# A change to a kernel

A Trainium2 kernel in Tile. Each change is traced through the code before it is run; then its result is given, and at the end why.

## The inputs

From the reference program:

~~~python
D_MODEL = 1024
BATCH = 1
SEQ = 256
DEPTH = 2
N_MEM = 256
HEAD_DIM = 64
ROPE_THETA = 500000.0
ROPE_FRACTION = 4
RMS_EPS = 1e-6
NEG_INF = -1e30
TINY = 1e-20
DSA_HEADS = 8
DSA_IDX_HEADS = 8
DSA_IDX_DIM = 32
DSA_TOPK = 256
DSA_QBLOCK = 128
MOBA_HEADS = 8
MOBA_BLOCK = 256
MOBA_TOPK = 3
MOBA_QBLOCK = 32
NSA_HEADS = 16
NSA_GROUPS = 4
NSA_CMP_LEN = 32
NSA_CMP_STRIDE = 16
NSA_SEL_LEN = 64
NSA_SEL_TOPK = 16
NSA_WINDOW = 512
NSA_QBLOCK = 32
NSA_FORCE = 1e4
MEM_HEADS = 4
MEM_HEAD_DIM = 128
D_FF = ((8 * D_MODEL + 3 * 256 - 1) // (3 * 256)) * 256
AB_SIZES = (DSA_HEADS * HEAD_DIM, HEAD_DIM, HEAD_DIM, DSA_IDX_HEADS * DSA_IDX_DIM, DSA_IDX_DIM, DSA_IDX_HEADS, MOBA_HEADS * HEAD_DIM, MOBA_HEADS * HEAD_DIM, MOBA_HEADS * HEAD_DIM)
AB_WIDTH = sum(AB_SIZES)
AB_MIX_WIDTH = (DSA_HEADS + MOBA_HEADS) * HEAD_DIM
C_SIZES = (NSA_HEADS * HEAD_DIM,) + (NSA_GROUPS * HEAD_DIM,) * 6 + (NSA_HEADS * 3,)
C_WIDTH = sum(C_SIZES)
C_MIX_WIDTH = NSA_HEADS * HEAD_DIM
def setup_inputs(seed=0):
    out = dict(first_inputs(seed))
    for name, value in second_inputs(seed + 1).items():
        if name != "x":
            out[name + "_2"] = value
    return out
def setup_inputs(seed=0):
    import zlib
    import numpy as np
    out = dict(_drawn_inputs(seed))
    spreads = {}
    factors = {'norm_mem': 8.0,
     'norm_mem_src': 8.0,
     'dsa_q_norm': 8.0,
     'dsa_k_norm': 8.0,
     'moba_q_norm': 8.0,
     'moba_k_norm': 6.549,
     'nsa_q_norm': 8.0,
     'nsa_kcmp_norm': 8.0,
     'nsa_ksel_norm': 8.0,
     'nsa_kwin_norm': 8.0,
     'nsa_cmp_pos_k': 8.0,
     'mem_q_norm': 8.0,
     'mem_k_norm': 8.0,
     'norm1_g_2': 3.481,
     'pool_scale_2': 8.0,
     'conv_b_2': 14.545,
     'rg_b_r_2': 44.74,
     'rg_b_i_2': 64.0,
     'norm2_g_2': 12.571,
     'router_group_b_2': 28.091,
     'router_expert_b_2': 44.747,
     'norm_f_g_2': 8.164}
    for name, (base, spread) in spreads.items():
        noise = np.random.default_rng([zlib.crc32(name.encode()), seed]).standard_normal(out[name].shape)
        drawn = base * np.exp(spread * noise) if base else spread * noise
        out[name] = jnp.asarray(drawn.astype(out[name].dtype))
    for name, factor in factors.items():
        out[name] = (out[name] * factor).astype(out[name].dtype)
    return out
~~~

## The kernel

This version passes the check below. Parts that the changes do not touch are left out, as marked.

~~~python
import numpy as np
from contextlib import ExitStack
import concourse.bass as bass
import concourse.tile as tile
from concourse import mybir
FT = mybir.dt.float32
FR = mybir.dt.float32r
BF = mybir.dt.bfloat16
I32 = mybir.dt.int32
AF = mybir.ActivationFunctionType
OP = mybir.AluOpType
AX = mybir.AxisListType
S = 256
D = 1024
KT = 8
EPS = 1e-6
NEG = -1e30
SENT = -3e38
# ... lines 19 to 33 left out
    def __init__(self, t):
        self.t = t
    def __getitem__(self, ix):
        p, k, c = ix
        h = self.t[0].shape[1]
        return self.t[k // h][p, k % h, c]
# ... lines 40 to 46 stand in the diff
        self.tc, self.a, self.out, self.plan, self.stop = tc, a, out, plan, stop
        self.nc = tc.nc
        self.dry = plan is None
        self.order = []
        self.n_get = 0
        self.n_dma = 0
        self.n_split = 0
        self.free = 0
# ... lines 55 to 60 left out
        if not self.dry:
            self.first_raw = next((j for j, (_, sp) in enumerate(plan) if not sp), len(plan))
    def wsrc(self, key):
        name, idx, r0, nk, c0, nc_ = key
        w = self.a[name]
        for i in idx:
            w = w[i]
        return w[r0:r0 + nk * 128, c0:c0 + nc_].rearrange("(k p) n -> p k n", p=128)
    def _dma(self, j):
        key = self.plan[j][0]
        nk, n = key[3], key[5]
        pool = self.raw if self.n0 is None or (j - self.n0) % (self.RAW + self.RAW2) >= self.RAW2 else self.raw2
        t = pool.tile([128, nk, n], FT, tag="raw", name=f"raw{j}")
        self.nc.sync.dma_start(t, self.wsrc(key))
        self.rawt[j] = t
    def _split(self, j, half):
# ... lines 77 to 81 left out
        nk, n = key[3], key[5]
        h = nk // 2
        raw = self.rawt[j][:, half * h:(half + 1) * h, :]
# ... lines 85 to 87 left out
        self.nc.vector.tensor_tensor(lo, raw, hi, op=OP.subtract)
# ... lines 89 to 94 left out
    def wget(self, name, idx, r0, nk, c0, n, split=True):
        key = (name, tuple(idx), r0, nk, c0, n)
        if self.dry:
            self.order.append((key, split))
            return (NULL, NULL) if split else NULL
        i = self.n_get
        assert self.plan[i] == (key, split), (i, self.plan[i], key)
        self.n_get += 1
        self.free = max(self.free, i - 1)
        self.prefetch(2 * i + 1 + self.AHEAD)
        return self.spl.pop(i)
# ... lines 106 to 128 left out
        self.raw2 = pool
# ... lines 130 to 166 left out
    def run(self, gen):
        for c in gen:
            self.tick(c)
    def bank(self, name="b"):
        return self.ps.tile([128, 512], FT, tag="b", name=name)
    def mm(self, out, lhsT, rhs, start, stop):
        self.nc.tensor.matmul(out, lhsT, rhs, start=start, stop=stop, skip_group_check=True)
    def mm3(self, out, xh, xl, wh, wl, start, stop):
        self.mm(out, xh, wh, start, False)
        self.mm(out, xh, wl, False, False)
        self.mm(out, xl, wh, False, stop)
    def bcast_load(self, dst, src_row, n):
        self.nc.sync.dma_start(dst, bass.AP(tensor=src_row.tensor, offset=src_row.offset, ap=[[0, 128], [1, n]])
                                 if not self.dry else NULL)
    def small_load(self, dst, src):
        self.nc.sync.dma_start(dst, src)
    def rstd(self, dst, ss, width, n):
# ... lines 184 to 198 stand in the diff
                V.tensor_tensor(o[:, hs], xf[t][:, hs], gain[:, hs], op=OP.mult)
            for h in range(2):
                hs = slice(512 * h, 512 * h + 512)
                V.tensor_scalar(o[:, hs], o[:, hs], rs[:, t:t + 1], None, op0=OP.mult)
            xs.append(o)
        return xs
    def split_T(self, xs, name, mid=None, dst=None):
        nc = self.nc
        if dst:
            hi, lo = dst
        else:
            hi = self.xt.tile([128, KT, S], FR, tag="xth", name=name + "h")
            lo = self.xt.tile([128, KT, S], FR, tag="xtl", name=name + "l")
        for t in range(2):
            for h in range(2):
                b = self.bank("xT")
                for k in range(4):
                    kk = h * 4 + k
                    nc.tensor.transpose(b[:, k * 128:(k + 1) * 128], xs[t][:, kk * 128:(kk + 1) * 128], self.ident)
                bv = b.rearrange("p (k n) -> p k n", k=4)
                dh = hi[:, 4 * h:4 * h + 4, t * 128:(t + 1) * 128]
                nc.scalar.activation(dh, bv, AF.Copy)
                nc.vector.tensor_tensor(lo[:, 4 * h:4 * h + 4, t * 128:(t + 1) * 128], bv, dh, op=OP.subtract)
            if t == 0 and mid:
                mid((hi, lo))
        return hi, lo
    def proj_x(self, xT, name, idx, c0, n, epi, nk=4):
        hi, lo = xT
        banks = [self.bank("pj0"), self.bank("pj1")]
        for c in range(KT // nk):
            wh, wl = self.wget(name, idx, c * nk * 128, nk, c0, n)
            for t in range(2):
                ts_ = slice(t * 128, (t + 1) * 128)
                for k in range(nk):
                    kk = c * nk + k
# ... lines 234 to 237 left out
    def first_proj(self, xs, hname, name, idx, c0, n, epi):
        w = [self.wget(name, idx, c * 512, 4, c0, n) for c in range(2)]
        def one(xT, t):
            ts_ = slice(t * 128, (t + 1) * 128)
# ... lines 242 to 247 left out
        xT = self.split_T(xs, hname, lambda xT: one(xT, 0))
        one(xT, 1)
        return xT
    def new_y(self):
        return [[self.bank("y"), self.bank("y")], [self.bank("y"), self.bank("y")]]
    def outp(self, y, xh, xl, name, idx, r0, nk, start, stop, ts=(0, 1), hold=None):
        if hold:
            wh, wl = hold[0]
        else:
            wh, wl = self.wget(name, idx, r0, nk, 0, D)
            if hold is not None:
                hold.append((wh, wl))
        for t in ts:
            ts_ = slice(t * 128, (t + 1) * 128)
            for h in range(2):
                hs = slice(h * 512, (h + 1) * 512)
                for k in range(nk):
                    self.mm3(y[t][h], xh(k)[:, ts_], xl(k)[:, ts_], wh[:, k, hs], wl[:, k, hs],
                             start and k == 0, stop and k == nk - 1)
                    yield 3 * 512 / 2400.0
# ... lines 268 to 275 left out
    def head_norm(self, srcs, nh, dh, gain, dst):
        nc = self.nc
        ss = self.sm.tile([128, 2, 16], FT, tag="hss", name="hss", bufs=2)
        n = nh * dh
        hv = lambda a: a.rearrange("p (h d) -> p h d", h=nh)
        for t in range(len(srcs)):
            scr = self.wk.tile([128, 512], FT, tag="hsc", name="hsc", bufs=1)
# ... lines 283 to 320 left out
    def fr(self, b):
        return b if self.dry else b.bitcast(FR)
# ... lines 323 to 353 left out
    def consts(self):
        nc, a, cp, V = self.nc, self.a, self.cp, self.nc.vector
        self.x = cp.tile([128, 2, D + 1], FT, name="x")
        self.xr = [self.x[:, t, :] for t in range(2)]
        nc.sync.dma_start(self.x[:, 0, :D], a["x"][0][0:128, :])
        self.g0 = self.gain_row("norm_mix", 0)
        nc.sync.dma_start(self.x[:, 1, :D], a["x"][0][128:256, :])
        pi_ = cp.tile([128, 2], I32, name="pi_")
        nc.scalar.dma_start(pi_, a["positions"].rearrange("b (t p) -> p (b t)", p=128))
        hp = self.hp = cp.tile([128, 1024], FT, name="hp")
        src = a["head_gains"]
        nc.scalar.dma_start(hp, bass.AP(tensor=src.tensor, offset=src.offset, ap=[[0, 128], [1, 1024]]) if not self.dry else NULL)
        self.preload()
        V.memset(self.x[:, :, D:], 0.032)
        self.mhalf = cp.tile([128, 16], FT, name="mhalf")
        V.memset(self.mhalf, -0.5)
        jp = self.jp = cp.tile([128, 128], I32, name="jp")
        nc.gpsimd.iota(jp, pattern=[[1, 128]], base=0, channel_multiplier=-1)
        self.ident = cp.tile([128, 128], FT, name="ident")
        V.tensor_scalar(self.ident, jp, 0.0, None, op0=OP.is_equal)
        self.identb = cp.tile([128, 128], BF, name="identb")
        V.tensor_scalar(self.identb, jp, 0.0, None, op0=OP.is_equal)
        self.identr = cp.tile([128, 128], FR, name="identr")
        V.tensor_copy(self.identr, self.ident)
        self.diag01 = cp.tile([128, 128], FT, name="diag01")
        V.tensor_scalar(self.diag01, jp, 0.0, None, op0=OP.is_le)
        self.caus1 = cp.tile([128, 256], FT, name="caus1")
        V.memset(self.caus1[:, :128], 0.0)
        self.diagf = self.caus1[:, 128:]
        V.tensor_scalar(self.diagf, jp, 0.0, NEG, op0=OP.is_gt, op1=OP.mult)
        self.diagb = cp.tile([128, 128], BF, name="diagb")
        V.tensor_copy(self.diagb, self.diagf)
# ... lines 386 to 392 stand in the diff
          "nsa_ksel_norm", "nsa_kwin_norm")
    def hgain(self, n):
        i = self.HG.index(n)
        return self.hp[:, 64 * i:64 * i + 64]
    TS = {"ks": "ka", "kw": "kb", "qn": "qa"}
    def tables(self, which):
        V, cp = self.nc.vector, self.tp
        cs, sn = self.cs, self.sn
        def tab(name, g, o=0, hf=8):
            C = cp.tile([128, 2, 2 * hf], FT, tag=f"rC{self.TS.get(name, name)}", name=f"rC{name}")
            Sg = cp.tile([128, 2, 2 * hf], FT, tag=f"rS{self.TS.get(name, name)}", name=f"rS{name}")
            gb = lambda c: g[:, None, c:c + hf].to_broadcast([128, 2, hf])
            c_, s_ = cs[:, :, o:o + hf], sn[:, :, o:o + hf]
            if g is None:
# ... lines 407 to 415 left out
            self.rt[name] = (C, Sg)
        def kgain(name, q, k, keep=16):
            g = cp.tile([128, 64], FT, tag=f"g{self.TS.get(name, name)}", name=f"g{name}")
# ... lines 419 to 439 left out
        g = self.gp.tile([128, D], FT, tag="gain", name="gain")
        self.bcast_load(g, src, D)
        return g
    def rope_base(self, pi_):
        nc, cp, V = self.nc, self.cp, self.nc.vector
        NF = 12
# ... lines 446 to 448 left out
        fr = cp.tile([128, NF], FT, name="fr")
# ... lines 450 to 459 left out
        V.tensor_scalar(k, k, MAGIC, None, op0=OP.subtract)
# ... lines 461 to 470 left out
        V.tensor_tensor(k, k, r, op=OP.min)
# ... lines 472 to 497 left out
    def mixer_ab(self):
        nc, at = self.nc, self.at
        xs = self.norm_tok(self.xr, self.g0)
# ... lines 501 to 525 left out
        xT = self.first_proj(xs, "h0", "ab_w_in", (0,), 512, 424, epi_idx)
# ... lines 527 to 532 left out
                tmp = self.wk.tile([128, D + 1], FT, tag="xs", name="qktmp", bufs=3)[:, :D].rearrange("p (t n) -> p t n", t=2)
# ... lines 534 to 559 left out
        for t in (1, 0):
            N = 256 if t else 128
# ... lines 562 to 566 left out
                rl = self.wk.tile([128, D + 1], FT, tag="scr", name="rl", bufs=1)
# ... lines 568 to 575 left out
        for r in range(8):
            for t in range(2):
                m8 = mx[:, 2 * r + t, :]
# ... lines 579 to 590 left out
        class Unit:
# ... lines 592 to 594 left out
            def s(u):
# ... lines 596 to 615 left out
                u.nm = K.sm.tile([128, 2], FT, tag="nm", name="nm", bufs=4)
                u.sm = K.sm.tile([128, 2], FT, tag="se", name="se", bufs=4)
# ... lines 618 to 636 left out
            def c(u):
# ... lines 638 to 641 left out
                for k in range(2):
                    for w in (u0[0], u):
                        es = slice(64 * w.e, 64 * w.e + 64)
# ... lines 645 to 667 left out
    def mixer_nsa(self):
        nc, at, K, F, done = self.nc, self.at, self, self.fillers, self.done
        self.tables("nsa")
        xs = self.norm_tok(self.xr, self.gain_row("norm_mix", 1))
# ... lines 672 to 678 left out
        nc.gpsimd.iota(ip, pattern=[[-128, 2], [0, 2], [16, 15]], base=31, channel_multiplier=-1)
        nc.vector.tensor_scalar(cmpb, ip, 0.0, NEG, op0=OP.is_gt, op1=OP.mult)
# ... lines 681 to 692 left out
        def cmp_gen(j):
            s = "kv"[j]
            if True:
                wd = [self.wk.tile([128, D + 1], FT, tag="xs", name="w1d", bufs=3)[:, :D].rearrange("p (l e) -> p l e", e=64)
                      for _ in range(2)]
# ... lines 698 to 709 left out
                xg = self.wk.tile([128, D + 1], FT, tag="scr", name="xg", bufs=1)[:, :960].rearrange("p (l g n) -> p l g n", l=32, g=2)
# ... lines 711 to 786 left out
                tmp = self.wk.tile([128, D + 1], FT, tag="xs", name="nqt", bufs=3)[:, :D].rearrange("p (t n) -> p t n", t=2)
# ... lines 788 to 806 left out
        xT = self.first_proj(xs, "h1", "nsa_w_in", (0,), 0, 512, q0_epi)
        xh, xl = xT
# ... lines 809 to 855 left out
        class Unit:
# ... lines 857 to 859 left out
            def s(u):
# ... lines 861 to 863 left out
                N = 256 if t else 128
# ... lines 865 to 871 left out
                u.nm = K.sm.tile([128, 2], FT, tag="nm", name="nm", bufs=4)
# ... lines 873 to 884 left out
                    PTs[u.h] = K.wk.tile([128, D + 1], FT, tag="xs", name="PT", bufs=3)[:, :768].rearrange("p (r n) -> p r n", r=2)
# ... lines 886 to 947 left out
        V = self.nc.vector
        ms = []
        for t in range(2):
            m = self.wk.tile([128, D + 1], FT, tag="xs", name="memx", bufs=3)
# ... lines 952 to 955 left out
    def mem_kv(self, i):
        nc, mp, V = self.nc, self.mp, self.nc.vector
# ... lines 958 to 964 left out
        def piece(c):
            wh, wl = self.wget("mem_w_kv", (i,), 0, 8, 256 * c, 256)
            b = self.bank("kv")
            for t in range(2):
                ts_ = slice(t * 128, (t + 1) * 128)
# ... lines 970 to 973 left out
            bs = [b[:, t * 256:(t + 1) * 256] for t in range(2)]
# ... lines 975 to 990 left out
    def mem_attn(self, i):
        nc, at, K = self.nc, self.at, self
        xs = self.norm_tok(self.xr, self.gain_row("norm_mem", i))
# ... lines 994 to 1011 left out
        hold = [[], []]
        class Unit:
            def __init__(u, h, t):
                u.h, u.t = h, t
            def s(u):
# ... lines 1017 to 1020 left out
                u.nm = K.sm.tile([128, 2], FT, tag="nm", name="nm", bufs=4)
                u.sm = K.sm.tile([128, 2], FT, tag="se", name="se", bufs=4)
# ... lines 1023 to 1035 left out
            def c(u):
                ts_ = slice(u.t * 128, (u.t + 1) * 128)
# ... lines 1038 to 1052 left out
    def ffn(self, i):
        nc, at = self.nc, self.at
        g = self.gain_row("norm_ffn", i)
        xs = self.norm_tok(self.xr, g)
        xh, xl = self.split_T(xs, "hf")
# ... lines 1058 to 1060 left out
        for j in range(NG):
            if True:
                bs = [self.bank("gu"), self.bank("gu")]
# ... lines 1064 to 1080 left out
            if j == NG - 1:
                two = (prev, cur)
                hold = [[], []]
# ... lines 1084 to 1093 left out
    def block2(self):
        nc, at, wk = self.nc, self.at, self.wk
        xs = self.norm_tok(self.xr, self.gain_row("norm1_g_2", 0))
# ... lines 1097 to 1100 left out
        rw = at.tile([128, 2, 8, 64], FT, name="rw")
# ... lines 1102 to 1105 left out
        V = nc.vector
        V.tensor_scalar(s0, lam, -1.0, None, op0=OP.mult)
        V.tensor_tensor(s1, s0, lam, op=OP.min)
        nc.scalar.activation(s1, s1, AF.Exp)
        V.tensor_scalar(s2, s1, 2.0, None, op0=OP.add)
        V.reciprocal(s2, s2)
        V.tensor_tensor(s1, s1, s2, op=OP.mult)
        V.tensor_tensor(s2, s1, s1, op=OP.mult)
# ... lines 1114 to 1117 left out
        V.tensor_tensor(s3, s3, s1, op=OP.mult)
        V.tensor_scalar(s0, s0, 0.0, None, op0=OP.max)
        V.scalar_tensor_tensor(s0, s3, 2.0, s0, op0=OP.mult, op1=OP.add)
        V.tensor_scalar(s1, s0, 8.0, None, op0=OP.mult)
# ... lines 1122 to 1124 left out
        nc.gpsimd.iota(ic, pattern=[[0, 4], [1, 16]], base=1, channel_multiplier=0, allow_small_or_imprecise_dtypes=True)
# ... lines 1126 to 1128 left out
        xh, xl = self.split_T(xs, "hz")
        def wst(name, c0, nk, epi, mh=None, ml=None, per=2):
# ... lines 1131 to 1154 left out
        def gates(c):
            for m in (2 * c, 2 * c + 1):
                b = self.bank("rg")
                for j in range(2):
                    for e in range(2):
                        es = slice(64 * e, 64 * e + 64)
# ... lines 1161 to 1173 left out
        u = w4(wk.tile([128, D + 1], FT, tag="xs", name="pu", bufs=3))
# ... lines 1175 to 1184 left out
        V.tensor_tensor(flat(i_), flat(i_), flat(xc), op=OP.mult)
        V.tensor_tensor(flat(a2), flat(r_), flat(r_), op=OP.mult)
        V.scalar_tensor_tensor(flat(T_), flat(a2), 1.0, flat(T_), op0=OP.add, op1=OP.mult)
        nc.scalar.activation(flat(T_), flat(T_), AF.Sqrt)
        V.tensor_tensor(flat(T_), flat(T_), flat(i_), op=OP.mult)
# ... lines 1190 to 1192 left out
        A = w4(wk.tile([128, D + 1], FT, tag="xs", name="pA", bufs=3))
        B = w4(wk.tile([128, D + 1], FT, tag="scr", name="pB", bufs=1))
# ... lines 1195 to 1217 left out
        def act_evac(dst, fn):
            def mk(c):
                def epi(q, b):
                    nc.scalar.activation(dst[:, 2 * c:2 * c + 2, :], v2(b), fn)
# ... lines 1222 to 1229 left out
        V.tensor_tensor(flat(hs), flat(hs), flat(gate), op=OP.mult)
        nc.scalar.activation(flat(yh), flat(hs), AF.Copy)
        V.tensor_tensor(flat(yl), flat(hs), flat(yh), op=OP.subtract)
# ... lines 1233 to 1241 left out
        mg = at.tile([128, 8, S], FT, tag="T", name="mg")
        for c in range(2):
            def epi(q, b, c=c):
                o = slice(4 * c + 2 * q, 4 * c + 2 * q + 2)
                V.tensor_tensor(mg[:, o, :], ga[:, o, :], v2(b), op=OP.mult)
            wst("proj_a_2", 512 * c, 4, epi, yah, yal, per=4)
# ... lines 1248 to 1255 stand in the diff
                    V.tensor_tensor(t, gb[:, o, :], v2(b), op=OP.mult)
                    V.tensor_tensor(mg[:, o, :], mg[:, o, :], t, op=OP.add)
# ... lines 1258 to 1385 stand in the diff
                b = self.bank("xg")
                for kk in range(2):
                    k = 2 * k2 + kk
# ... lines 1389 to 1395 stand in the diff
                if k2 % 2:
                    V.tensor_copy(xg[:, 2 * k2:2 * k2 + 2, :], ov)
# ... lines 1398 to 1413 stand in the diff
                    w = [self.wget(nm, (0, e0 + e), 512 * c, 4, 0, 512, split=False) for e in range(2)]
                    for k in range(4):
                        for e in range(2):
                            self.mm(o[es[e], :], xg[:, 4 * c + k, sl[e]], w[e][:, k, :], c == 0 and k == 0, c == 1 and k == 3)
            hg = mo.tile([128, 512], FT, tag="hg", name="hg", bufs=2)
# ... lines 1419 to 1458 stand in the diff
        rv = nc.values_load(cnti[0:1, 0:1], min_val=0, max_val=S)
# ... lines 1460 to 1476 stand in the diff
                    bs = [self.bank("og"), self.bank("og")]
                    for c in range(4):
                        w = ow().rearrange("p (k n) -> p k n", k=2)
                        nc.sync.dma_start(w, self.wsrc((nm, (0, e), 256 * c, 2, 0, 512)))
                        for k in range(2):
                            for t in range(2):
# ... lines 1483 to 1489 stand in the diff
                    V.tensor_tensor(hg, hg, res[1][t], op=OP.mult)
                    b = self.bank("oT")
                    for k in range(4):
                        nc.tensor.transpose(b[:, k * 128:(k + 1) * 128], hg[:, k * 128:(k + 1) * 128], self.ident)
                    V.tensor_copy(hT[:, t, :], b)
                ys = self.new_y()
                for c in range(4):
                    w = ow()
                    nc.sync.dma_start(w, self.wsrc(("exp_w_down_2", (0, e), 128 * c, 1, 0, D))[:, 0, :])
                    for t in range(2):
                        for h in range(2):
                            self.mm(ys[t][h], hT[:, t, c * 128:(c + 1) * 128], w[:, h * 512:(h + 1) * 512], c == 0, c == 3)
                for t in range(2):
                    for h in range(2):
                        xv = self.x[:, t, h * 512:(h + 1) * 512]
                        V.scalar_tensor_tensor(xv, ys[t][h], cov[:, t, e:e + 1], xv, op0=OP.mult, op1=OP.add)
    def emit(self):
        tc = self.tc
        self.done = set()
        P = lambda name, **k: tc.tile_pool(name=name, **k)
        with ExitStack() as ctx:
            E = ctx.enter_context
            self.cp = E(P("cp", bufs=1))
            self.sm = E(P("sm", bufs=2))
            self.gp = E(P("gp", bufs=1))
# ... lines 1515 to 1518 left out
            if not self.front(P):
                for t in range(2):
                    self.nc.sync.dma_start(self.out[0][t * 128:(t + 1) * 128, :], self.x[:, t, :D])
                return
            with P("mo", bufs=1, reuse_waits="tile") as self.at, P("raw2", bufs=self.RAW2, reuse_waits="tile") as raw2:
                self.open_raw2(raw2)
                self.moe()
    def front(self, P):
        with P("wk", bufs=2) as self.wk, P("xt", bufs=2) as self.xt, P("split", bufs=self.NSPLIT) as self.split:
# ... lines 1528 to 1545 left out
            with P("at", bufs=1) as self.at:
                self.block2()
                self.g2 = self.gain_row("norm2_g_2", 0)
# ... lines 1549 to 1551 left out
def body(tc, a, out, stop=None):
# ... lines 1553 to 1558 left out
_INS = ['x', 'mem', 'positions', 'norm_mix', 'norm_mem', 'norm_mem_src', 'norm_ffn', 'ab_w_in', 'ab_w_out',
        'nsa_w_in', 'nsa_w_out', 'mem_w_q', 'mem_w_kv', 'mem_w_o', 'ffn_w_in', 'ffn_w_out', 'norm1_g_2', 'w_in_2',
        'proj_a_2', 'proj_b_2', 'w_out_2', 'norm2_g_2', 'exp_w_gate_2', 'exp_w_up_2', 'exp_w_down_2', 'norm_f_g_2']
def layout(inputs):
    I = {k: np.asarray(v) for k, v in inputs.items()}
    out = {n: np.ascontiguousarray(I[n]) for n in _INS}
    out["head_gains"] = np.concatenate([I[n].reshape(-1) for n in Kern.HG + ("mem_q_norm", "mem_k_norm")])
    out["cmp_w1"] = np.ascontiguousarray(np.stack(
        [I[f"nsa_cmp_w1_{s}"][0].reshape(32, 64, 64).transpose(1, 0, 2) for s in "kv"]))
    out["cmp_w2"] = np.ascontiguousarray(np.stack([I[f"nsa_cmp_w2_{s}"][0] for s in "kv"], axis=1))
    out["cmp_pos"] = np.ascontiguousarray(np.stack([I[f"nsa_cmp_pos_{s}"][0].T for s in "kv"], axis=1))
    rows = [I["conv_w_2"][0, j] for j in range(4)] + [I[n][0] for n in ("conv_b_2", "rg_b_r_2", "rg_b_i_2", "rg_lambda_2")]
    rows.append(np.concatenate([I["pool_scale_2"][0]] * 2))
    out["chan_params"] = np.ascontiguousarray(np.stack(rows).reshape(9, 8, 128).transpose(2, 0, 1))
    out["pool_w_t"] = np.ascontiguousarray(I["pool_w_2"][0].transpose(1, 0, 2))
    rg = np.stack([I["rg_w_r_2"][0], I["rg_w_i_2"][0]]).reshape(2, 8, 2, 64, 64)
# ... lines 1575 to 1581 stand in the diff
    from concourse.bass_utils import run_bass_kernel_spmd as _run
    nc = _bacc.Bacc("TRN2", target_bir_lowering=False, num_devices=1)
    arrays, args = {}, {}
    for name, arr in layout(inputs).items():
        arrays[f"in_{name}_dram"] = arr
        args[name] = nc.dram_tensor(f"in_{name}_dram", arr.shape, mybir.dt.from_np(arr.dtype),
                                    kind="ExternalInput").ap()
    out = nc.dram_tensor("out_0_dram", (1, S, D), FT, kind="ExternalOutput").ap()
# ... lines 1590 to 1593 left out
~~~

## The check

Each version is built for the chip and then run in the instruction-level simulator with its race detector on. The run must end, and the outputs must be finite and agree with the reference within bounds. A version can fail by a data race, a semaphore race, a deadlock, NaN or inf, wrong values, a read of memory that it has not written, or a refusal by the build. The simulator fills memory that was never written with NaN and refuses most reads of bytes that still belong to an earlier tile. Tile gives a tile its slot at its first write; tiles of one tag take their slots in the order in which the code first writes them, while other ready work may be reordered; a deadlock over slots is found when the kernel is built.

## Change 1, to the kernel above

~~~diff
--- before.py
+++ after.py
@@ -40,7 +40,7 @@
 class Kern:
     MANUAL = ()
     RAW = 3
-    RAW2 = 9
+    RAW2 = 11
     AHEAD = 2
     NSPLIT = 4
     def __init__(self, tc, a, out, plan, stop=None):
@@ -184,15 +184,15 @@
         nc = self.nc
         nc.gpsimd.tensor_scalar(dst, ss, 1.0 / width, EPS, op0=OP.mult, op1=OP.add)
         nc.gpsimd.tensor_tensor(dst, dst, self.mhalf[:, :n], op=OP.pow)
-    def norm_tok(self, xf, gain, outs=None):
+    def norm_tok(self, xf, gain, outs=None, scr=None):
         nc, V = self.nc, self.nc.vector
         ss = self.sm.tile([128, 2], FT, tag="nss", name="nss", bufs=2)
         rs = self.sm.tile([128, 2], FT, tag="nrs", name="nrs", bufs=2)
         xs = []
         for t in range(2):
             o = outs[t] if outs else self.wk.tile([128, D + 1], FT, tag="xs", name="xs", bufs=3)
-            scr = self.wk.tile([128, D + 1], FT, tag="scr", name="scr", bufs=1)
-            nc.scalar.activation(scr, xf[t], AF.Square, scale=1.0 / 32, accum_out=ss[:, t:t + 1])
+            junk = scr if scr else self.wk.tile([128, D + 1], FT, tag="scr", name="scr", bufs=1)
+            nc.scalar.activation(junk, xf[t], AF.Square, scale=1.0 / 32, accum_out=ss[:, t:t + 1])
             nc.gpsimd.tensor_tensor(rs[:, t:t + 1], ss[:, t:t + 1], self.mhalf[:, :1], op=OP.pow)
             for h in range(2):
                 hs = slice(512 * h, 512 * h + 512)
@@ -386,7 +386,8 @@
         self.rope_base(pi_)
         self.tables("ab")
         self.rwt = cp.tile([128, KT, 20], FT, name="rwt")
-        self.rb = cp.tile([20, 1], FT, name="rb")
+        self.rb = cp.tile([1, 20], FT, name="rb")
+        self.warm = cp.tile([128, 1], FT, name="warm")
         nc.sync.dma_start(self.rwt, a["router_w"])
         nc.sync.dma_start(self.rb, a["router_b"])
     HG = ("dsa_q_norm", "dsa_k_norm", "moba_q_norm", "moba_k_norm", "nsa_q_norm", "nsa_kcmp_norm",
@@ -1248,8 +1249,12 @@
         mh = self.xt.tile([128, 8, S], FR, tag="xth", name="mgh")
         ml = self.xt.tile([128, 8, S], FR, tag="xtl", name="mgl")
         y = None
-        for c in range(5):
-            if c < 4:
+        hold = [[], []]
+        def out2(q, ts=(0, 1), hold=None):
+            self.run(self.outp(y, lambda k: mh[:, 2 * q + k, :], lambda k: ml[:, 2 * q + k, :],
+                               "w_out_2", (0,), 256 * q, 2, q == 0, q == 3, ts, hold))
+        for c in range(4):
+            if True:
                 def epi(q, b, c=c):
                     o = slice(2 * c, 2 * c + 2)
                     t = at.tile([128, 2, S], FT, tag="gt", name="gt", bufs=1)
@@ -1258,128 +1263,89 @@
                     nc.scalar.activation(mh[:, o, :], mg[:, o, :], AF.Copy)
                     V.tensor_tensor(ml[:, o, :], mg[:, o, :], mh[:, o, :], op=OP.subtract)
                 wst("proj_b_2", 256 * c, 8, epi, yh, yl)
-            if c >= 1:
-                q = c - 1
-                if y is None:
-                    y = self.new_y()
-                self.run(self.outp(y, lambda k: mh[:, 2 * q + k, :], lambda k: ml[:, 2 * q + k, :],
-                                   "w_out_2", (0,), 256 * q, 2, q == 0, q == 3))
+            if c == 1:
+                y = self.new_y()
+            if 1 <= c < 3:
+                out2(c - 1)
+        for t in range(2):
+            for q in (2, 3):
+                out2(q, (t,), hold[q - 2])
         self.resid(y)
+        nc.scalar.activation(self.warm, ml[:, 7, 0:1], AF.Exp, scale=0.0)
     CAP = 64
     def moe(self):
         nc, mo, V = self.nc, self.at, self.nc.vector
-        self.wk = mo
-        two = lambda tag: [mo.tile([128, D], FT, tag=tag, name=tag, bufs=2) for _ in range(2)]
-        xs = self.norm_tok(self.xr, self.g2, two("ywl"))
+        g4 = self.g4 = lambda name, dt=FT: mo.tile([128, D + 1], dt, tag="g4", name=name, bufs=4)
+        xs = self.norm_tok(self.xr, self.g2, [g4("xs0"), g4("xs1")], g4("junk"))
         h2h = mo.tile([128, 2, D], FR, name="h2h")
         h2l = mo.tile([128, 2, D], FR, name="h2l")
-        rwh = mo.tile([128, KT, 20], FR, name="rwh")
-        rwl = mo.tile([128, KT, 20], FR, name="rwl")
-        rwt, rb = self.rwt, self.rb
-        nc.scalar.activation(rwh, rwt, AF.Copy)
-        V.tensor_tensor(rwl, rwt, rwh, op=OP.subtract)
+        rw = mo.tile([128, KT, 40], FR, name="rw")
+        nc.scalar.activation(rw[:, :, 0:20], self.rwt, AF.Copy)
+        V.tensor_tensor(rw[:, :, 20:40], self.rwt, rw[:, :, 0:20], op=OP.subtract)
+        one = mo.tile([1, 128], FT, name="one")
+        V.memset(one, 1.0)
         jt = mo.tile([128, 128], BF, name="jt")
-        V.tensor_scalar(jt, self.jp, 0.0, None, op0=OP.is_gt)
+        V.tensor_scalar(jt, self.jp, 0.0, None, op0=OP.is_ge)
         onesb = mo.tile([128, 128], BF, name="onesb")
         V.memset(onesb, 1.0)
         io = mo.tile([128, 64], FT, name="io")
-        nc.gpsimd.iota(io, pattern=[[1, 64]], base=0, channel_multiplier=0, allow_small_or_imprecise_dtypes=True)
+        nc.gpsimd.iota(io, pattern=[[1, 64]], base=1, channel_multiplier=0, allow_small_or_imprecise_dtypes=True)
         c4 = mo.tile([128, 4], FT, name="c4")
         nc.gpsimd.iota(c4, pattern=[[-1, 4]], base=4, channel_multiplier=0, allow_small_or_imprecise_dtypes=True)
-        xh, xl = self.split_T(xs, "h2", dst=[mo.tile([128, KT, S], FR, tag="xg", name="h2T", bufs=2) for _ in range(2)])
-        for t in range(2):
-            nc.scalar.activation(h2h[:, t, :], xs[t], AF.Copy)
-            V.tensor_tensor(h2l[:, t, :], xs[t], h2h[:, t, :], op=OP.subtract)
-        b = self.bank("rt")
-        for k in range(KT):
-            self.mm3(b[:20, :256], rwh[:, k, :], rwl[:, k, :], xh[:, k, :], xl[:, k, :], k == 0, k == KT - 1)
-        lgT = mo.tile([20, S], FT, name="lgT")
-        nc.scalar.activation(lgT, b[:20, :256], AF.Identity, bias=rb)
-        b = self.bank("rt2")
-        for t in range(2):
-            nc.tensor.transpose(b[:, t * 20:(t + 1) * 20], lgT[:, t * 128:(t + 1) * 128], self.ident[:20, :20])
-        lg = mo.tile([128, 2, 20], FT, name="lg")
-        V.tensor_copy(lg, b[:, :40].rearrange("p (t n) -> p t n", t=2))
         sm = lambda n, *s: mo.tile([128, *s], FT, name=n)
-        gm, Z, rz = sm("gm", 2), sm("Z", 2), sm("rz", 2)
-        ge, oh = sm("ge", 2, 4), sm("oh", 2, 4)
+        wkr, r8 = sm("wkr", 2, 24), sm("r8", 2, 8)
+        V.memset(wkr[:, :, 16:], -2e38)
+        V.memset(r8, -2e38)
+        lb = self.bank("rt")
+        lv = lb[:, :80].rearrange("p (t n) -> p t n", t=2)
+        def logits(xT, t):
+            ts_ = slice(t * 128, (t + 1) * 128)
+            self.mm(lv[:, t, 0:20], one, self.rb, t == 0, False)
+            for k in range(KT):
+                self.mm(lv[:, t, :], xT[0][:, k, ts_], rw[:, k, :], False, False)
+                self.mm(lv[:, t, 0:20], xT[1][:, k, ts_], rw[:, k, 0:20], False, k == KT - 1)
+            nc.scalar.activation(h2h[:, t, :], xs[t][:, :D], AF.Copy)
+            V.tensor_tensor(h2l[:, t, :], xs[t][:, :D], h2h[:, t, :], op=OP.subtract)
+        xT = self.split_T(xs, "h2", lambda xT: logits(xT, 0),
+                          [mo.tile([128, KT, S], FR, tag="xg", name="h2T", bufs=2) for _ in range(2)])
+        logits(xT, 1)
+        lg = sm("lg", 2, 20)
+        V.tensor_copy(lg, lv[:, :, 20:40])
+        V.tensor_tensor(lg, lg, lv[:, :, 0:20], op=OP.add)
+        gm, gx, Z, rz = sm("gm", 2), sm("gx", 2), sm("Z", 2), sm("rz", 2)
+        ge, oh, pen = sm("ge", 2, 4), sm("oh", 2, 4), sm("pen", 2, 4)
         bc4 = lambda a: a[:, :, None].to_broadcast([128, 2, 4])
         V.tensor_reduce(gm, lg[:, :, 0:4], axis=AX.X, op=OP.max)
         V.tensor_tensor(ge, lg[:, :, 0:4], bc4(gm), op=OP.subtract)
         nc.scalar.activation(ge, ge, AF.Exp)
-        V.tensor_reduce(Z, ge, axis=AX.X, op=OP.add)
-        V.reciprocal(rz, Z)
-        V.tensor_scalar(oh, ge, 1.0, None, op0=OP.is_equal)
-        V.tensor_tensor(oh, oh, c4[:, None, :].to_broadcast([128, 2, 4]), op=OP.mult)
-        V.tensor_reduce(gm, oh, axis=AX.X, op=OP.max)
-        V.tensor_tensor(oh, oh, bc4(gm), op=OP.is_equal)
-        V.tensor_scalar(oh, oh, -1.0, -NEG, op0=OP.add, op1=OP.mult)
-        wkr = sm("wkr", 2, 24)
-        V.memset(wkr[:, :, 16:], -2e38)
-        V.tensor_tensor(wkr[:, :, 0:16].rearrange("p t (g e) -> p t g e", g=4),
-                        lg[:, :, 4:20].rearrange("p t (g e) -> p t g e", g=4),
-                        oh[:, :, :, None].to_broadcast([128, 2, 4, 4]), op=OP.add)
-        m8, r8 = sm("m8", 2, 8), sm("r8", 2, 8)
-        V.memset(r8, -2e38)
-        A, ex, comb = sm("A", 2, 24), sm("ex", 2, 16), sm("comb", 2, 16)
+        V.scalar_tensor_tensor(oh, ge, 1.0, c4[:, None, :].to_broadcast([128, 2, 4]), op0=OP.is_equal, op1=OP.mult)
+        V.tensor_reduce(gx, oh, axis=AX.X, op=OP.max)
+        V.tensor_tensor(pen, oh, bc4(gx), op=OP.is_lt)
+        V.scalar_tensor_tensor(wkr[:, :, 0:16].rearrange("p t (g e) -> p t g e", g=4),
+                               pen[:, :, :, None].to_broadcast([128, 2, 4, 4]), NEG,
+                               lg[:, :, 4:20].rearrange("p t (g e) -> p t g e", g=4), op0=OP.mult, op1=OP.add)
+        m8 = sm("m8", 2, 8)
+        rp, ex, comb = sm("rp", 2, 24), sm("ex", 2, 16), sm("comb", 2, 16)
+        A = mo.tile([128, 2, 16], BF, name="A")
         for t in range(2):
             V.max(out=m8[:, t, :], in_=wkr[:, t, :])
         V.tensor_copy(r8[:, :, 0:2], m8[:, :, 0:2])
         for t in range(2):
-            V.match_replace(out=A[:, t, :], in_to_replace=r8[:, t, :], in_values=wkr[:, t, :], imm_value=SENT)
-        V.tensor_scalar(A, A, SENT, None, op0=OP.is_equal)
-        A16 = A[:, :, 0:16]
-        V.tensor_tensor(ex, wkr[:, :, 0:16], m8[:, :, 0:1].to_broadcast([128, 2, 16]), op=OP.subtract)
-        nc.scalar.activation(ex, ex, AF.Exp)
-        V.tensor_tensor(ex, ex, A16, op=OP.mult)
-        V.tensor_reduce(Z, ex, axis=AX.X, op=OP.add)
-        V.reciprocal(Z, Z)
-        V.tensor_tensor(Z, Z, rz, op=OP.mult)
-        V.tensor_tensor(comb, ex, Z[:, :, None].to_broadcast([128, 2, 16]), op=OP.mult)
-        Ab = mo.tile([128, 2, 16], BF, name="Ab")
-        V.tensor_copy(Ab, A16)
+            V.match_replace(out=rp[:, t, :], in_to_replace=r8[:, t, :], in_values=wkr[:, t, :], imm_value=SENT)
+        V.tensor_scalar(A, rp[:, :, 0:16], SENT, None, op0=OP.is_equal)
         b = self.bank("pos")
-        self.mm(b[:, 0:16], jt, Ab[:, 0, :], True, True)
-        self.mm(b[:, 16:32], onesb, Ab[:, 0, :], False, False)
-        self.mm(b[:, 16:32], jt, Ab[:, 1, :], False, True)
-        self.mm(b[:, 32:48], onesb, Ab[:, 0, :], False, False)
-        self.mm(b[:, 32:48], onesb, Ab[:, 1, :], False, True)
-        posm = sm("posm", 2, 16)
-        V.scalar_tensor_tensor(posm, b[:, :32].rearrange("p (t n) -> p t n", t=2), 1.0, A16, op0=OP.add, op1=OP.mult)
-        V.tensor_scalar(posm, posm, -1.0, None, op0=OP.add)
-        cnt = sm("cnt", 1)
-        V.tensor_reduce(cnt, b[:, 32:48], axis=AX.X, op=OP.max)
-        cnti = mo.tile([128, 1], I32, name="cnti")
-        V.tensor_copy(cnti, cnt)
-        Dm = mo.tile([128, 2, 16, 64], FR, name="Dm")
-        for t in range(2):
-            V.tensor_tensor(Dm[:, t], io[:, None, :].to_broadcast([128, 16, 64]),
-                            posm[:, t, :, None].to_broadcast([128, 16, 64]), op=OP.is_equal)
-        DT = mo.tile([128, 8, S], FR, name="DT")
-        cmh = mo.tile([128, 2, 16], FR, name="cmh")
-        cml = mo.tile([128, 2, 16], FR, name="cml")
-        V.tensor_copy(cmh, comb)
-        V.tensor_tensor(cml, comb, cmh, op=OP.subtract)
-        pair = lambda t, p: Dm[:, t, 2 * p:2 * p + 2, :].rearrange("p e s -> p (e s)")
-        cwS = sm("cwS", 8)
-        def dispatch_T():
-            for q in range(4):
-                b = self.bank("dT")
-                br = b.bitcast(FR) if not self.dry else b
-                for p in range(2):
-                    for t in range(2):
-                        c = p * 256 + t * 128
-                        nc.tensor.transpose(br[:, c:c + 128], pair(t, 2 * q + p), self.identr)
-                nc.scalar.activation(DT[:, 2 * q:2 * q + 2, :], b.rearrange("p (k n) -> p k n", k=2), AF.Copy)
-            b = self.bank("cw")
-            for p in range(8):
-                o = b[:, p * 16:(p + 1) * 16]
-                for t in range(2):
-                    self.mm(o, pair(t, p), cmh[:, t, :], p == 0 and t == 0, False)
-                    self.mm(o, pair(t, p), cml[:, t, :], False, t == 1)
-            V.tensor_copy(cwS[0:64, :], b[0:64, 0:127:18])
-            V.tensor_copy(cwS[64:128, :], b[64:128, 1:128:18])
-        xgs = {}
+        self.mm(b[:, 0:16], jt, A[:, 0, :], True, True)
+        self.mm(b[:, 16:32], onesb, A[:, 0, :], False, False)
+        self.mm(b[:, 16:32], jt, A[:, 1, :], False, True)
+        self.mm(b[:, 32:48], onesb, A[:, 0, :], False, False)
+        self.mm(b[:, 32:48], onesb, A[:, 1, :], False, True)
+        pos = sm("pos", 2, 16)
+        V.tensor_tensor(pos, b[:, :32].rearrange("p (t n) -> p t n", t=2), A, op=OP.mult)
+        Ds, xgs = {}, {}
+        def one_hot(q):
+            d = Ds[q] = mo.tile([128, 2, 4, 64], FR, tag="Dm", name="Dm", bufs=2)
+            V.tensor_tensor(d, io[:, None, None, :].to_broadcast([128, 2, 4, 64]),
+                            pos[:, :, 4 * q:4 * q + 4, None].to_broadcast([128, 2, 4, 64]), op=OP.is_equal)
         def gather(q):
             xg = mo.tile([128, KT, 256], FT, tag="xg", name="xg", bufs=2)
             for k2 in range(4):
@@ -1389,7 +1355,7 @@
                     ks = slice(k * 128, (k + 1) * 128)
                     o = b[:, kk * 256:(kk + 1) * 256]
                     for t in range(2):
-                        d = Dm[:, t, 4 * q:4 * q + 4, :].rearrange("p e s -> p (e s)")
+                        d = Ds[q][:, t].rearrange("p e s -> p (e s)")
                         self.mm(o, h2h[:, t, ks], d, t == 0, False)
                         self.mm(o, h2l[:, t, ks], d, False, t == 1)
                 ov = b.rearrange("p (k n) -> p k n", k=2)
@@ -1398,16 +1364,46 @@
                 else:
                     nc.scalar.activation(xg[:, 2 * k2:2 * k2 + 2, :], ov, AF.Copy)
             xgs[q] = xg
+        one_hot(0)
         gather(0)
-        self.overflow(h2h, h2l, comb, posm, cnti)
-        dispatch_T()
+        V.tensor_reduce(Z, ge, axis=AX.X, op=OP.add)
+        V.reciprocal(rz, Z)
+        V.tensor_tensor(ex, wkr[:, :, 0:16], m8[:, :, 0:1].to_broadcast([128, 2, 16]), op=OP.subtract)
+        nc.scalar.activation(ex, ex, AF.Exp)
+        V.tensor_tensor(ex, ex, A, op=OP.mult)
+        V.tensor_reduce(Z, ex, axis=AX.X, op=OP.add)
+        V.reciprocal(Z, Z)
+        V.tensor_tensor(Z, Z, rz, op=OP.mult)
+        V.tensor_tensor(comb, ex, Z[:, :, None].to_broadcast([128, 2, 16]), op=OP.mult)
+        cm = mo.tile([128, 2, 2, 16], FR, name="cm")
+        V.tensor_copy(cm[:, 0], comb)
+        V.tensor_tensor(cm[:, 1], comb, cm[:, 0], op=OP.subtract)
+        cnt = sm("cnt", 1)
+        V.tensor_reduce(cnt, b[:, 32:48], axis=AX.X, op=OP.max)
+        cnti = mo.tile([128, 1], I32, name="cnti")
+        V.tensor_copy(cnti, cnt)
+        cwS = sm("cwS", 8)
+        def back(p):
+            d = lambda t: Ds[p // 2][:, t, 2 * (p % 2):2 * (p % 2) + 2, :].rearrange("p e s -> p (e s)")
+            b = self.bank("dT")
+            for t in range(2):
+                nc.tensor.transpose(self.fr(b)[:, t * 128:(t + 1) * 128], d(t), self.identr)
+            DT = mo.tile([128, S], FR, tag="DT", name="DT", bufs=2)
+            nc.scalar.activation(DT, b[:, :256], AF.Copy)
+            b = self.bank("cw")
+            for t in range(2):
+                for j in range(2):
+                    self.mm(b[:, 0:2], d(t), cm[:, j, t, 2 * p:2 * p + 2], t == 0 and j == 0, t == 1 and j == 1)
+            V.tensor_copy(cwS[0:64, p:p + 1], b[0:64, 0:1])
+            V.tensor_copy(cwS[64:128, p:p + 1], b[64:128, 1:2])
+            return DT
         y = self.new_y()
+        es = [slice(0, 64), slice(64, 128)]
         for p in range(8):
             e0, q = 2 * p, p // 2
             xg = xgs[q]
             o0 = (p % 2) * 128
             sl = [slice(o0, o0 + 64), slice(o0 + 64, o0 + 128)]
-            es = [slice(0, 64), slice(64, 128)]
             gb, ub = self.bank("g"), self.bank("u")
             for nm, o in (("exp_w_gate_2", gb), ("exp_w_up_2", ub)):
                 for c in range(2):
@@ -1419,40 +1415,43 @@
             nc.scalar.activation(hg, gb, AF.Silu)
             V.tensor_tensor(hg, hg, ub, op=OP.mult)
             if p % 2 == 0 and q < 3:
+                one_hot(q + 1)
                 gather(q + 1)
+            DT = back(p)
             tb = self.bank("hT")
             for k in range(4):
                 nc.tensor.transpose(tb[:, k * 128:(k + 1) * 128], hg[:, k * 128:(k + 1) * 128], self.ident)
             hT = mo.tile([128, 4, 128], FT, tag="hT", name="hT", bufs=2)
             V.tensor_copy(hT, tb.rearrange("p (k n) -> p k n", k=4))
             yb = [self.bank("yd"), self.bank("yd")]
-            for c in range(2):
-                w = [self.wget("exp_w_down_2", (0, e0 + e), 256 * c, 2, 0, D, split=False) for e in range(2)]
-                for k in range(2):
+            nk = 1 if p == 7 else 2
+            for c in range(4 // nk):
+                w = [self.wget("exp_w_down_2", (0, e0 + e), 128 * nk * c, nk, 0, D, split=False) for e in range(2)]
+                for k in range(nk):
+                    kk = nk * c + k
                     for h in range(2):
                         for e in range(2):
-                            self.mm(yb[h][es[e], :], hT[:, 2 * c + k, es[e]], w[e][:, k, h * 512:(h + 1) * 512],
-                                    c == 0 and k == 0, c == 1 and k == 1)
-            yw = mo.tile([128, D], FT, tag="yw", name="yw", bufs=1)
-            ywh = mo.tile([128, D], FR, tag="ywh", name="ywh", bufs=2)
-            ywl = mo.tile([128, D], FR, tag="ywl", name="ywl", bufs=2)
+                            self.mm(yb[h][es[e], :], hT[:, kk, es[e]], w[e][:, k, h * 512:(h + 1) * 512], kk == 0, kk == 3)
+            yw, ywh, ywl = g4("yw"), g4("ywh", FR), g4("ywl", FR)
             for h in range(2):
                 hs = slice(h * 512, (h + 1) * 512)
                 nc.scalar.activation(yw[:, hs], yb[h], AF.Copy, scale=cwS[:, p:p + 1])
                 V.tensor_copy(ywh[:, hs], yw[:, hs])
                 V.tensor_tensor(ywl[:, hs], yw[:, hs], ywh[:, hs], op=OP.subtract)
             for t in range(2):
-                d = DT[:, p, t * 128:(t + 1) * 128]
+                d = DT[:, t * 128:(t + 1) * 128]
                 for h in range(2):
                     hs = slice(h * 512, (h + 1) * 512)
                     self.mm(y[t][h], d, ywh[:, hs], p == 0, False)
                     self.mm(y[t][h], d, ywl[:, hs], False, p == 7)
+            if p == 1:
+                self.overflow(h2h, h2l, comb, pos, cnti)
         self.resid(y)
         g = self.gain_row("norm_f_g_2")
-        xs = self.norm_tok(self.xr, g, two("ywl"))
+        xs = self.norm_tok(self.xr, g, [g4("xs0"), g4("xs1")], g4("junk"))
         for t in range(2):
-            nc.sync.dma_start(self.out[0][t * 128:(t + 1) * 128, :], xs[t])
-    def overflow(self, h2h, h2l, comb, posm, cnti):
+            nc.sync.dma_start(self.out[0][t * 128:(t + 1) * 128, :], xs[t][:, :D])
+    def overflow(self, h2h, h2l, comb, pos, cnti):
         nc, tc, V = self.nc, self.tc, self.nc.vector
         if self.dry:
             return
@@ -1460,17 +1459,17 @@
         mo = self.at
         with tc.If(rv > self.CAP):
             cov = mo.tile([128, 2, 16], FT, name="cov")
-            V.scalar_tensor_tensor(cov, posm, float(self.CAP), comb, op0=OP.is_ge, op1=OP.mult)
+            V.scalar_tensor_tensor(cov, pos, float(self.CAP), comb, op0=OP.is_gt, op1=OP.mult)
             xf = mo.tile([128, KT, S], FT, tag="xg", name="oxf", bufs=2)
             for t in range(2):
-                x = mo.tile([128, D], FT, tag="yw", name="oh2", bufs=1)
+                x = self.g4("oh2")[:, :D]
                 V.tensor_tensor(x, h2h[:, t, :], h2l[:, t, :], op=OP.add)
                 for h in range(2):
                     b = self.bank("oT")
                     for k in range(4):
                         nc.tensor.transpose(b[:, k * 128:(k + 1) * 128], x[:, h * 512 + k * 128:h * 512 + (k + 1) * 128], self.ident)
                     V.tensor_copy(xf[:, 4 * h:4 * h + 4, t * 128:(t + 1) * 128], b.rearrange("p (k n) -> p k n", k=4))
-            ow = lambda: mo.tile([128, D], FT, tag="ywl", name="ow", bufs=2)
+            ow = lambda: self.g4("ow")[:, :D]
             for e in range(16):
                 res = []
                 for nm in ("exp_w_gate_2", "exp_w_up_2"):
@@ -1483,7 +1482,7 @@
                                 self.mm(bs[t], xf[:, 2 * c + k, t * 128:(t + 1) * 128], w[:, k, :],
                                         c == 0 and k == 0, c == 3 and k == 1)
                     res.append(bs)
-                hT = mo.tile([128, 2, 512], FT, tag="ywh", name="ohT", bufs=2)
+                hT = self.g4("ohT")[:, :D].rearrange("p (t n) -> p t n", t=2)
                 for t in range(2):
                     hg = mo.tile([128, 512], FT, tag="hg", name="ohg", bufs=2)
                     nc.scalar.activation(hg, res[0][t], AF.Silu)
@@ -1575,7 +1574,7 @@
     out["rg_w_t"] = np.ascontiguousarray(rg.transpose(2, 3, 0, 1, 4).reshape(128, 2, 8, 64))
     rwt = np.concatenate([I["router_group_w_2"][0], I["router_expert_w_2"][0]], axis=1)
     out["router_w"] = np.ascontiguousarray(rwt.reshape(8, 128, 20).transpose(1, 0, 2))
-    out["router_b"] = np.concatenate([I["router_group_b_2"][0], I["router_expert_b_2"][0]])[:, None].copy()
+    out["router_b"] = np.concatenate([I["router_group_b_2"][0], I["router_expert_b_2"][0]])[None].copy()
     return out
 def kernel(**inputs):
     import concourse.bacc as _bacc
~~~

### Trace

1. The hunks, in order.
 - `RAW2` 9 to 11: two more 8 KiB slots in `raw2`.
 - `norm_tok` takes an optional `scr` tile.
 - `rb` becomes [1,20]; `warm` [128,1] is new in `cp`.
 - `block2`: the `proj_b_2`/`w_out_2` loop is reshaped; the last two output chunks run t by t with `hold`; a dummy Exp follows.
 - `moe`: tag `g4` (4 × [128, D+1]) replaces `ywl`, `ywh`, `yw` and `scr`; `rw` merges `rwh`/`rwl`; the router writes logits token-major in bank `rt`; `jt`, `io` and `pos` become 1-based.
 - `Dm` becomes two [128,2,4,64] slots, and `DT`/`cwS` are produced per pair in `back(p)`.
 - `overflow` moves after p=1; down weights of p=7 use nk=1.
 - `overflow` takes its scratch from `g4`; `router_b` is laid out as [1,20].

2. Space in the last phase. Removed from `mo`: `ywl` 8192, `scr` 4100, `yw` 4096, `ywh` 8192, `rwh`+`rwl` 1280, `Dm` 8192, `DT` 8192, `lgT` 1024, about 43,268 bytes. Added: `g4` 4 × 4100 = 16400, `rw` 1280, `one` 512, `Dm` 2 × 2048 = 4096, `DT` 2 × 1024 = 2048, `cm` 256, about 24,600. The saving is about 18.6 KB against 2 × 8192 = 16384 for `raw2`. Small tiles change by a few hundred bytes and `cp` by under 100. The total falls slightly.

3. `norm_tok`. `xf[t]` is D+1 wide and `junk` is [128, D+1], so shapes agree. The junk tile is written by ACT for both t, and nobody reads it. In `g4`, first writes go junk, xs0, xs1: three of four slots. Column D of xs0 and xs1 is never written; is it read? Readers use `xs[t][:, :D]`, the transposes stop at 1024, and the output DMA takes `[:, :D]`. No. `scr if scr` tests the truth of a tile object; a tile handle without a length or truth method is true, but the class itself is not printed. `self.wk` is no longer set to `mo`, so only a false tile would reach the closed pool.

4. `block2`. Old order of gets: b0, b1, w0, b2, w1, b3, w2, w3. New: b0, b1, w0, b2, w1, b3, then t=0 gets w2 and w3, and t=1 reuses `hold`. An empty list is false, so `outp` fetches and then appends since it `is not None`; at t=1 it is non-empty. The order is unchanged. Holding two split pairs could starve a later split, but all gets in `moe` shown are `split=False`, and `ffn` already holds two. Start is q==0 and stop q==3 for each t: q=0,1 cover both t, and q=2,3 cover each once. The `warm` Exp reads `ml[:, 7, 0:1]`, written by the epilogue at c=3, and is Exp(0) for finite input.

5. Router bank. `one` is [1,128] and `rb` [1,20], so the product is [128,20], K=1. At t=0 the start flag clears the bank's bits and writes columns 0–19. The first `rw[:, k, :]` matmul adds in 0–19 and, by the Trainium skill's PSUM page, overwrites in 20–39 where bits are clear. At t=1, without start, columns 40–59 have clear bits and are overwritten. Only one start is used, so the two open groups do not clear each other. Columns 20–39 hold xh·wl, columns 0–19 hold bias + xh·wh + xl·wh; `lg` is their sum. The DVE add takes one PSUM operand. Both `lg` operations depend on the last matmul, and Tile orders them.

6. Group choice. `oh` = (ge==1)·c4, `gx` its maximum, `pen` = 1 where oh < gx. `wkr` = pen·(−1e30) + logits: the chosen group gets its logits and the others −1e30. `wkr[:, :, 16:]` and `r8` are memset earlier. `A` becomes bf16 0/1 from `rp == SENT`, exact.
 Is the `scalar_tensor_tensor` with views [128,2,4,4] encodable? The Trainium skill says the `s3s3d3_tt` layout has three 3-D patterns and no immediate, so an instruction with an immediate may have less room. The output reduces to (24,2),(1,16), `lg` to (20,2),(1,16), and `pen` to (1,8),(0,4): each fits two free dimensions if patterns are merged. Whether the builder merges them, or needs to, is not visible. A residual doubt stays.

7. Positions. `jp` = j − p, so `is_ge` gives an inclusive prefix; chosen tokens have pos ≥ 1, others 0, and `io` runs 1..64. Unchosen tokens match nothing. Overflow tests `pos > 64`, equal to the old 0-based ≥ 64. `cnti > 64` is unchanged. Closures `gather` and `back` assign local `b`, so the later `cnt` read still sees the pos bank.

8. `one_hot`, `gather`, `back`. d is [128,2,4,64], three free dimensions, as the former `wkr` tensor_tensor had. p=0: Ds[0] exists, Ds[1] is built, and back(0) reads Ds[0] halves 0–1. p=2: Ds[2] takes Ds[0]'s slot, last read by back(1). p=6: no new gather; back(6), back(7) read Ds[3]. In `back`, the matmul gives [128,2] = sum of one-hot × combine weight; rows 0–63 take column 0 (expert 2p) and rows 64–127 column 1, matching the slot halves. `cm` is written before the loop.
 The `xg` tag: h2T hi, lo; gather(0) takes hi's slot after the router matmuls; gather(1) takes lo's; gather(2) follows the pair p=1.

9. PSUM in the loop. `y` takes four banks at its first write at the end of p=0. At p=1, four remain: gb and ub, freed by Silu and multiply; then gather, dT, cw, hT and two yd in turn. No step needs more than four. This presumes eight banks in `ps`; its creation is left out.

10. Overflow at p=1, now with `y` open. Gate and up banks: 2+2, plus y 4, is eight. The `oT` bank at t=0 would be a ninth. `res[0][0]` is last read by Silu and `res[1][0]` by the multiply, both before the transposes in dependence, so two banks are free by then. `ys` then needs four: t=1's gate and up and both `oT` are consumed by the copies. Eight again, no cycle.
 `g4` there: two `oh2`, then eight `ow`, then `ohT` and four `ow`; live at most 1+3, and earlier yw/ywh/ywl of p=1 are read before. `xf` takes xg(0)'s slot, dead after p=1, while xg(1) keeps its own. `hg` of p=1 is read before. The x update adds cov·ys; `resid(y)` adds later, and h2h is separate from x, so no stale input arises.
 Could a raw DMA issued before the If wait on a reader after it? `self.free = max(self.free, i - 1)` counts only gets already used; the prefetch body is left out, so its limit is not checked.

11. Weight gets. For p=7, four chunks × two experts of nk=1; kk = c runs 0..3, start at 0, stop at 3. The dry pass builds the same keys. The tile [128,1,1024] is smaller than its 8 KiB slot.
 Tail: `g4` yw, ywh, ywl of p take three slots; p+1's yw takes the fourth and later ones wait for older readers, which precede them. The final junk and xs tiles follow p=7's releases.

12. No printed line leads to a failure. The riskiest new access is the overflow's ninth bank request with `y` held open; it closes on `V.tensor_tensor(hg, hg, res[1][t], op=OP.mult)`, which frees t=0's pair before the transposes. The main remaining doubts are a build refusal of the [128,2,4,4] `scalar_tensor_tensor` and the unseen prefetch limit around the If. The forecast is a pass.

Verdict before the run: it passes the check (chance of passing: 77 in 100).

### Result

The version deadlocked.

~~~text
DeadlockException: Deadlock detected!
Tile Dm_13246 (needed by I-13247, InstTensorTensor from kernel.py::1347) is waiting for a slot of tag 'Dm' (without tag= or offset=, a tile's tag is its name) of pool 'mo' (bufs=2); all of that tag's slots are held by Dm_11006, Dm_12973.
Tile oT_11246 (needed by I-11240, BassTileConditionalBlock from kernel.py::1460) is waiting for a slot of tag 'b' of pool 'ps' (bufs=8); only 4 of that tag's slots are held (by y_10953, y_10954, y_10955, y_10956), but this control-flow block can't start until as many are free as its body uses.
Tile raw177_12934 (needed by I-12935, InstDMACopy from kernel.py::74) is waiting for a slot of tag 'raw' of pool 'raw2' (bufs=11); all of that tag's slots are held by raw163_11113, raw167_11137, raw168_11139, raw169_11149, raw170_11151, raw171_11185, raw172_11187, raw173_11197, raw174_11199, raw175_12922, raw176_12924.
Tile raw178_12936 (needed by I-12937, InstDMACopy from kernel.py::74) is waiting for a slot of tag 'raw' of pool 'raw' (bufs=3); all of that tag's slots are held by raw164_11115, raw165_11125, raw166_11127.
If the tiles on a line above must be live at the same time, raise bufs= for their tag or give some of them another tag.
  line 1589, in kernel: with tile.TileContext(nc) as tc:
~~~

## Why change 1 failed

Another version passed the same check. Against the failing version:

~~~diff
--- before.py
+++ after.py
@@ -1397,6 +1397,7 @@
             V.tensor_copy(cwS[0:64, p:p + 1], b[0:64, 0:1])
             V.tensor_copy(cwS[64:128, p:p + 1], b[64:128, 1:2])
             return DT
+        self.overflow(h2h, h2l, comb, pos, cnti)
         y = self.new_y()
         es = [slice(0, 64), slice(64, 128)]
         for p in range(8):
@@ -1444,8 +1445,6 @@
                     hs = slice(h * 512, (h + 1) * 512)
                     self.mm(y[t][h], d, ywh[:, hs], p == 0, False)
                     self.mm(y[t][h], d, ywl[:, hs], False, p == 7)
-            if p == 1:
-                self.overflow(h2h, h2l, comb, pos, cnti)
         self.resid(y)
         g = self.gain_row("norm_f_g_2")
         xs = self.norm_tok(self.xr, g, [g4("xs0"), g4("xs1")], g4("junk"))
@@ -1471,7 +1470,7 @@
                     V.tensor_copy(xf[:, 4 * h:4 * h + 4, t * 128:(t + 1) * 128], b.rearrange("p (k n) -> p k n", k=4))
             ow = lambda: self.g4("ow")[:, :D]
             for e in range(16):
-                res = []
+                hg = [mo.tile([128, 512], FT, tag="hg", name="ohg", bufs=2) for _ in range(2)]
                 for nm in ("exp_w_gate_2", "exp_w_up_2"):
                     bs = [self.bank("og"), self.bank("og")]
                     for c in range(4):
@@ -1481,27 +1480,29 @@
                             for t in range(2):
                                 self.mm(bs[t], xf[:, 2 * c + k, t * 128:(t + 1) * 128], w[:, k, :],
                                         c == 0 and k == 0, c == 3 and k == 1)
-                    res.append(bs)
+                    for t in range(2):
+                        if nm == "exp_w_gate_2":
+                            nc.scalar.activation(hg[t], bs[t], AF.Silu)
+                        else:
+                            V.tensor_tensor(hg[t], hg[t], bs[t], op=OP.mult)
                 hT = self.g4("ohT")[:, :D].rearrange("p (t n) -> p t n", t=2)
                 for t in range(2):
-                    hg = mo.tile([128, 512], FT, tag="hg", name="ohg", bufs=2)
-                    nc.scalar.activation(hg, res[0][t], AF.Silu)
-                    V.tensor_tensor(hg, hg, res[1][t], op=OP.mult)
                     b = self.bank("oT")
                     for k in range(4):
-                        nc.tensor.transpose(b[:, k * 128:(k + 1) * 128], hg[:, k * 128:(k + 1) * 128], self.ident)
+                        nc.tensor.transpose(b[:, k * 128:(k + 1) * 128], hg[t][:, k * 128:(k + 1) * 128], self.ident)
                     V.tensor_copy(hT[:, t, :], b)
-                ys = self.new_y()
-                for c in range(4):
-                    w = ow()
-                    nc.sync.dma_start(w, self.wsrc(("exp_w_down_2", (0, e), 128 * c, 1, 0, D))[:, 0, :])
+                for h in range(2):
+                    ys = [self.bank("oy"), self.bank("oy")]
+                    for c in range(2):
+                        w = ow().rearrange("p (k n) -> p k n", k=2)
+                        nc.sync.dma_start(w, self.wsrc(("exp_w_down_2", (0, e), 256 * c, 2, 512 * h, 512)))
+                        for k in range(2):
+                            kk = 2 * c + k
+                            for t in range(2):
+                                self.mm(ys[t], hT[:, t, kk * 128:(kk + 1) * 128], w[:, k, :], kk == 0, kk == 3)
                     for t in range(2):
-                        for h in range(2):
-                            self.mm(ys[t][h], hT[:, t, c * 128:(c + 1) * 128], w[:, h * 512:(h + 1) * 512], c == 0, c == 3)
-                for t in range(2):
-                    for h in range(2):
                         xv = self.x[:, t, h * 512:(h + 1) * 512]
-                        V.scalar_tensor_tensor(xv, ys[t][h], cov[:, t, e:e + 1], xv, op0=OP.mult, op1=OP.add)
+                        V.scalar_tensor_tensor(xv, ys[t], cov[:, t, e:e + 1], xv, op0=OP.mult, op1=OP.add)
     def emit(self):
         tc = self.tc
         self.done = set()
~~~

The cause is the new place of `self.overflow(h2h, h2l, comb, pos, cnti)`: after pair p=1, with `y = self.new_y()` open. The four `y` banks are first written at the end of p=0 and stay live until `self.resid(y)`, since the `y` matmuls run to `p == 7`.

The message gives the deciding rule: the control-flow block "can't start until as many are free as its body uses". Tag `b` has 8 slots and `y_10953` to `y_10956` hold four, so the body's figure exceeds four. How Tile arrives at that figure is not printed.

Tiles of one tag are first written in code order. The banks of pairs 2 to 7 therefore queue behind the block's first bank, `oT_11246`; those pairs must finish before `y` is released, and the block waits for `y`. The `Dm` and raw waits are likely consequences: those slots belong to pairs that cannot proceed.

Repair hunks 1 and 2 call `overflow` before `new_y`, which breaks the cycle, as in the first kernel, where the call also preceded `new_y`. Hunks 3 and 4 keep two `og` or `oy` banks per group where four were kept. The first kernel passed with the four-bank body, and the move takes away the `y` holders that the message names; either half alone is not run. This is a cure, not a silenced check.

On a chip. The build stops while the instructions are being ordered, so no program exists and nothing reaches a chip.

The trace in hindsight. Step 10 went wrong: "Eight again, no cycle." It counted banks inside the body as though each last reader freed a slot for the next tile, and accepted 4 + 4 = 8 as a fit. It did not ask what a `tc.If` must have free before it starts, although the block is scheduled as one discrete unit.

The printed code showed the danger: `y` stays held across the block until `self.resid(y)`, every bank of pairs 2 to 7 comes later in tag `b`, and the call had moved from before `new_y` to after p=1. A body touching `res`, `oT` and `ys` against exactly four free slots left no margin.

Step 12 named the right place but closed it on the multiply that frees t=0's pair, which cannot free anything before the block starts. In step 8, `gather(2)` runs inside p=2, after its gate and up matmuls; the `xg` reuse it closes still holds. Step 9 lists a gather at p=1, but `if p % 2 == 0 and q < 3:` runs it only at even p; its count of four is not affected.

To carry over. When a change moves a `tc.If` body to where tiles of its tag stay open across it, compare the slots left with what the whole body uses, not only with a live peak counted line by line, and check whether the holders can be released only by work queued behind the block.
